# A change to a kernel

A Trainium2 kernel in Tile for eight cores. Each change is traced through the code before it is run; then its result is given, and at the end why.

## The inputs

From the reference program:

~~~python
D_MODEL = 1024
BATCH = 1
SEQ = 512
DEPTH = 2
MEM_LEN = 256
GRID_W = 64
CHUNK = 128
Q_BLOCK = 128
EPS = 1e-6
GM_GROUPS = 4
GM_GROUP_DIM = 128
GM_WIDTH = GM_GROUPS * GM_GROUP_DIM
HEAD_DIM = 64
N_Q_HEADS = 8
N_KV_HEADS = 2
Q_PER_KV = N_Q_HEADS // N_KV_HEADS
ATT_WIDTH = N_Q_HEADS * HEAD_DIM
KV_WIDTH = N_KV_HEADS * HEAD_DIM
ROPE_THETA = 10000.0
MIX_WIDTH = GM_WIDTH + ATT_WIDTH
IN_WIDTH = 2 * GM_WIDTH + ATT_WIDTH + 2 * KV_WIDTH
SPLITS = (GM_WIDTH, 2 * GM_WIDTH, 2 * GM_WIDTH + ATT_WIDTH, 2 * GM_WIDTH + ATT_WIDTH + KV_WIDTH)
X_HEADS = 4
X_HEAD_DIM = D_MODEL // X_HEADS
N_EXPERTS = 16
EC_FACTOR = 2
EXPERT_FF = 1024
kernel_name = 'hybrid_gmlp_gqa_ec_encoder'
_drawn_inputs = setup_float32
def setup_float32(seed: int = 0) -> dict:
    key = jax.random.key(0)
    ks = jax.random.split(key, 24)
    def nrm(k, shape, scale):
        return jax.random.normal(k, shape, jnp.float32) * scale
    def gain(k, shape):
        return 1.0 + 0.05 * jax.random.normal(k, shape, jnp.float32)
    L, D = DEPTH, D_MODEL
    return {
        'x': nrm(ks[0], (BATCH, SEQ, D), 1.0),
        'mem': nrm(ks[1], (BATCH, MEM_LEN, D), 1.0),
        'mix_norm_g': gain(ks[2], (L, D)),
        'w_in': nrm(ks[3], (L, D, IN_WIDTH), D ** -0.5),
        'gm_v_norm_g': gain(ks[4], (L, GM_WIDTH)),
        'gm_w_s': nrm(ks[5], (L, GM_GROUPS, CHUNK, CHUNK), CHUNK ** -0.5),
        'gm_b_s': gain(ks[6], (L, GM_GROUPS, CHUNK)),
        'q_norm_g': gain(ks[7], (L, HEAD_DIM)),
        'k_norm_g': gain(ks[8], (L, HEAD_DIM)),
        'branch_norm_g': gain(ks[9], (L, 2, GM_WIDTH)),
        'w_out': nrm(ks[10], (L, MIX_WIDTH, D), MIX_WIDTH ** -0.5),
        'xattn_norm_g': gain(ks[11], (L, D)),
        'mem_norm_g': gain(ks[12], (D,)),
        'xattn_w_q': nrm(ks[13], (L, D, D), D ** -0.5),
        'xattn_w_kv': nrm(ks[14], (L, D, 2 * D), D ** -0.5),
        'xattn_w_o': nrm(ks[15], (L, D, D), D ** -0.5),
        'ffn_norm_g': gain(ks[16], (L, D)),
        'w_router': nrm(ks[17], (L, D, N_EXPERTS), D ** -0.5),
        'w_gate': nrm(ks[18], (L, N_EXPERTS, D, EXPERT_FF), D ** -0.5),
        'w_up': nrm(ks[19], (L, N_EXPERTS, D, EXPERT_FF), D ** -0.5),
        'w_down': nrm(ks[20], (L, N_EXPERTS, EXPERT_FF, D), EXPERT_FF ** -0.5),
        'final_norm_g': gain(ks[21], (D,)),
    }
def setup_float32(seed=0):
    import zlib
    import numpy as np
    out = dict(_drawn_inputs(seed))
    spreads = {}
    factors = {'xattn_norm_g': 5.971, 'mem_norm_g': 5.861, 'ffn_norm_g': 2.703}
    for name, (base, spread) in spreads.items():
        noise = np.random.default_rng([zlib.crc32(name.encode()), seed]).standard_normal(out[name].shape)
        drawn = base * np.exp(spread * noise) if base else spread * noise
        out[name] = jnp.asarray(drawn.astype(out[name].dtype))
    for name, factor in factors.items():
        out[name] = (out[name] * factor).astype(out[name].dtype)
    return out
def setup_inputs():
    return {k: jnp.asarray(v).astype(jnp.bfloat16) for k, v in setup_float32(0).items()}
~~~

## The kernel

This version passes the check below. Parts that the changes do not touch are left out, as marked.

~~~python
import math
import numpy as np
import concourse.bass as bass
import concourse.tile as tile
from concourse import mybir
D = mybir.dt
F32, F16, BF, F32R = D.float32, D.float16, D.bfloat16, D.float32r
I32 = D.int32
A = mybir.ActivationFunctionType
O = mybir.AluOpType
AX = mybir.AxisListType
G = [list(range(8))]
EPS = 1e-6
P = 128
EXP_SET = "natural_log_exp_and_others"
def input_shard_spec():
    c = ("core_a", "core_b", "hbm")
    return {
        "x": (None, c, None),
        "gm_w_s": (None, None, "hbm", None),
        "gm_b_s": (None, None, "hbm"),
        "w_gate": (None, c, None, None),
        "w_up": (None, c, None, None),
        "w_down": (None, c, None, None),
    }
def _tables():
# ... lines 27 to 31 left out
    C = np.repeat(cs, 2, axis=1).T
    S = np.repeat(sn, 2, axis=1).T.copy()
    S[0::2] *= -1
    rope = np.concatenate([np.tile(C, (2, 1)), np.tile(S, (2, 1))], 1).astype(np.float32)
# ... lines 36 to 39 left out
    i2 = np.tile(np.eye(64, dtype=np.float32), (2, 1))
    u = np.tile(np.triu(np.ones((64, 64), np.float32), 1), (2, 1))
    it = np.tile(np.arange(64, dtype=np.float32), 2)[:, None]
    cst = np.concatenate([ident, perm, blk, i2, u, it], 1).astype(np.float32)
    return rope, cst
def kernel(tc, ins, outs):
# ... lines 46 to 49 left out
    V, S, T, Q = nc.vector, nc.scalar, nc.tensor, nc.sync
    st = {"set": None, "pre": None, "since": []}
    def nosync(frm, to):
        tc.add_manual_dep(frm.ins, to.ins.name, mybir.DependencyInfo(mybir.DependencyClass.NoSync, mybir.DependencyReason.DATA), reason="act table order")
    def use_set(name):
        if st["set"] == name:
            return
        p = S.preload_act_table_set(name)
        for i in st["since"]:
            nosync(p, i)
        if st["pre"] is not None:
            nosync(p, st["pre"])
        st.update(set=name, pre=p, since=[])
    def act(out, in_, func, **kw):
        need = {A.Ln: EXP_SET, A.Exp: EXP_SET, A.Gelu_apprx_tanh: "gelu_apprx_tanh_and_others", A.Silu: "silu_and_others"}.get(func)
        if need:
            use_set(need)
        i = S.activation(out, in_, func, **kw)
        if need:
            nosync(i, st["pre"])
            st["since"].append(i)
        return i
    def mm(out, lhsT, rhs, start, stop, skip=False, **kw):
        return T.matmul(out, lhsT, rhs, start=start, stop=stop, skip_group_check=skip, **kw)
# ... lines 74 to 79 left out
    ):
        pid = nc.partition_id()
        def ps(shape, dtype=F32):
            return pp.tile(shape, dtype, tag="ps", name="ps")
        def wk(shape, dtype, tag, bufs=1):
            return kp.tile(shape, dtype, tag=tag, name=tag, bufs=bufs)
# ... lines 86 to 88 left out
        cst = cp.tile([P, 513], F32, name="cst")
        rope = cp.tile([P, 2, 64], F32, name="rope")
        rope_src = rope_d[:, :].rearrange("p (a t) -> p a t", a=2)
        gls = [cp.tile([64, 128], BF, name=f"gl{i}") for i in range(3)]
        rows, nrow = {}, [0, 0, 0]
        def gload(name, i, n, eng, parts):
            rows[name] = (i, nrow[i])
            for lo, hi, c0, c1, src, v in parts:
                o = gls[i][nrow[i] + lo : nrow[i] + hi, c0:c1]
                eng.dma_start(out=o if v is None else o.rearrange(v[0], **v[1]), in_=src)
            nrow[i] += n
        def rowsof(ap):
            return ap.rearrange("l (c p) -> (l c) p", p=128)
        gload("mix", 0, 16, S, [(0, 16, 0, 128, rowsof(ins["mix_norm_g"][:, :]), None)])
        S.dma_start(out=cst[:], in_=cst_d[:, :])
        for nm, key in (("qn", "q_norm_g"), ("kn", "k_norm_g")):
            src = ins[key][:, :].unsqueeze(1).broadcast_to([2, 2, 64])
            gload(nm, 1, 2, S, [(0, 2, 0, 128, src, ("l (s p) -> l s p", {"s": 2}))])
        gp = nc.gpsimd
        gp.dma_start(out=rope[:], in_=rope_src[:, :, bass.ds(pid * 64, 64)])
        gload("mem", 1, 8, gp, [(0, 8, 0, 128, ins["mem_norm_g"][:].rearrange("(c p) -> c p", p=128), None)])
        gload("gv", 1, 8, gp, [(0, 8, 0, 128, rowsof(ins["gm_v_norm_g"][:, :]), None)])
        bn = ins["branch_norm_g"]
        gload("bg", 1, 8, gp, [(4 * l, 4 * l + 4, 0, 128, bn[l, 0, :].rearrange("(c p) -> c p", p=128), None) for l in range(2)])
        gload("ba", 1, 8, gp, [(4 * l, 4 * l + 4, 0, 128, bn[l, 1, :].rearrange("(s c p) -> c s p", s=2, p=64), ("c (s p) -> c s p", {"s": 2})) for l in range(2)])
        gload("xat", 2, 16, gp, [(0, 16, 0, 128, rowsof(ins["xattn_norm_g"][:, :]), None)])
        gload("ffn", 2, 16, gp, [(0, 16, 0, 128, rowsof(ins["ffn_norm_g"][:, :]), None)])
        gload("fin", 2, 8, gp, [(0, 8, 0, 128, ins["final_norm_g"][:].rearrange("(c p) -> c p", p=128), None)])
        NB = 5
        DEPTH = 4
        sent = []
        def wload(out, in_):
            i = Q.dma_start(out=out, in_=in_)
            if len(sent) >= DEPTH:
                tc.add_manual_dep(i.ins, sent[-DEPTH].ins.name, mybir.DependencyInfo(mybir.DependencyClass.Sync, mybir.DependencyReason.DATA), reason="bound the weight queue")
            sent.append(i)
        W, todo = {}, []
        def grab(src, n=1024):
            t = wp.tile([P, 8, 1024], BF, tag="w", name="w", bufs=NB)
            for k in range(8):
                wload(t[:, k, 0:n], src[:, k, :])
            return t
        def kp_(v):
            return v.rearrange("(k p) n -> p k n", p=128)
        def load_out(l):
            t = wp.tile([P, 8, 1024], BF, tag="w", name="w", bufs=NB)
            src = ins["w_out"][l]
            for k in range(4):
                wload(t[:, k, :], kp_(src)[:, k, :])
            v = src[512:1024, :].rearrange("(s c p) n -> s p c n", s=2, p=64)
            for s in range(2):
                for c in range(2):
                    wload(t[s * 64 : s * 64 + 64, 4 + 2 * c : 6 + 2 * c, :], v[s][:, 2 * c : 2 * c + 2, :])
            return t
        def load_kv(l):
            t = wp.tile([P, 8, 256], BF, tag="wkv", name="wkv", bufs=2)
            v = ins["xattn_w_kv"][l].rearrange("(k p) (s n) -> p k s n", p=128, s=2)
            for s in range(2):
                wload(t[:, :, s * 128 : s * 128 + 128], v[:, :, s, bass.ds(pid * 128, 128)])
            return t
        for l in range(2):
            todo += [
                (("qkv", l), lambda l=l: grab(kp_(ins["w_in"][l])[:, :, 1024:1792], n=768)),
                (("uv", l), lambda l=l: grab(kp_(ins["w_in"][l])[:, :, 0:1024])),
                (("out", l), lambda l=l: load_out(l)),
                (("q", l), lambda l=l: grab(kp_(ins["xattn_w_q"][l]))),
                (("o", l), lambda l=l: grab(kp_(ins["xattn_w_o"][l]))),
            ]
            for nm, e in (("w_gate", 0), ("w_up", 0), ("w_gate", 1), ("w_up", 1), ("w_down", 0), ("w_down", 1)):
                todo.append(((nm, e, l), lambda nm=nm, e=e, l=l: grab(kp_(ins[nm][l, e]))))
        def more(n=1):
            for _ in range(n):
                if todo:
                    key, f = todo.pop(0)
                    W[key] = f()
        more(2)
        mem_in = xp.tile([P, 2, 1024], BF, tag="x2", name="mem_in")
        wload(mem_in[:], ins["mem"][0].rearrange("(c p) f -> p c f", p=128))
        wkvs = [load_kv(0)]
        more(1)
        wkvs.append(load_kv(1))
        ws = wk([64, 8, 128], BF, "vp")
        gp.dma_start(out=ws[:], in_=ins["gm_w_s"][:, :, :, :].rearrange("l g i j -> i (l g) j"))
        bs = cp.tile([P, 8, 64], BF, name="bs")
        gp.dma_start(out=bs[:], in_=ins["gm_b_s"][:, :, :].rearrange("l g i -> (l g i)").unsqueeze(0).broadcast_to([P, 512]))
        wr = cp.tile([P, 16, 16], BF, name="wr")
        gp.dma_start(out=wr[:], in_=ins["w_router"][:, :, :].rearrange("l (k p) e -> p (l k) e", p=128))
        more(2)
        id32, blk32 = cst[:, 0:128], cst[:, 256:384]
        i2, upper, iota = cst[:, 384:448], cst[:, 448:512], cst[:, 512:513]
        def const(dtype, src, m, a, name, n=P):
            t = cp.tile([P, n], dtype, name=name)
            V.tensor_scalar(t[:], src[:, 0:n], m, a, op0=O.mult, op1=O.add)
            return t
        idbf = const(BF, id32, 1.0, 0.0, "idbf")
        o1024 = const(F32R, id32, 0.0, 1.0 / 1024, "o1024")
        o512 = const(F32R, id32, 0.0, 1.0 / 512, "o512")
        b64r = const(F32R, blk32, 1.0 / 64, 0.0, "b64r")
        eps = cp.tile([P, 1], F32, name="eps")
        V.memset(eps[:], EPS)
        xT = cp.tile([P, 8, 64], F32, name="xT")
        xps = ps([P, 8, 64], BF)
        for c in range(8):
            T.transpose(xps[:, c, :], x_in[:, c * 128 : c * 128 + 128], idbf[0:64, 0:64])
        V.tensor_copy(xT[:], xps[:])
        gT = [cp.tile([P, 64], F32, name=f"gT{i}") for i in range(3)]
        def gains(i):
            n = nrow[i]
            gps = ps([P, 64], BF)
            T.transpose(gps[:, 0:n], gls[i][0:n, :], idbf[0:n, 0:n])
            V.tensor_copy(gT[i][:, 0:n], gps[:, 0:n])
        gains(0)
        def gain(name, l, n):
            i, a = rows[name]
            return gT[i][:, a + l * n : a + l * n + n]
        def consts2():
            r = {}
            r["id16"] = const(F16, id32, 1.0, 0.0, "id16")
            r["blkb"] = const(BF, blk32, 1.0, 0.0, "blkb")
            r["halfb"] = const(BF, blk32, 0.5, 0.0, "halfb")
            r["upi"] = cp.tile([P, 64], I32, name="upi")
            V.tensor_copy(r["upi"][:], upper)
            r["ccon"] = cp.tile([P, 512], BF, name="ccon")
            for c in range(8):
                V.memset(r["ccon"][:, c * 64 : c * 64 + 64], c * 0.5)
            r["b1024"] = const(BF, id32, 0.0, 1.0 / 1024, "b1024")
            r["b512"] = const(BF, id32, 0.0, 1.0 / 512, "b512")
# ... lines 216 to 219 left out
            for i in range(8):
                T.transpose(wps[:, i, :], ws[:, i, :], idbf[0:64, 0:64])
            r["wst"] = cp.tile([P, 8, 64], BF, name="wst")
            V.tensor_copy(r["wst"][:], wps[:])
            return r
        km, vm = {}, {}
        ac = [xp.tile([P, 8], F32, name=f"ac{l}") for l in range(2)]
        def exchange(stream, *parts):
            outs_ = [p[0] for p in parts]
            with tc.collective(replica_groups=G, shared_outs=outs_, sems=len(parts), stream=stream) as cc:
                incs = [cc.remote_dma_broadcast_einops(dst, src, remote_sem=s_, **kw) for s_, (dst, src, kw) in zip(cc.sems, parts)]
                for s_, inc, dst in zip(cc.sems, incs, outs_):
                    cc.wait_inc(s_, inc, acquire=[dst])
        def rstd_of(pst, n, tag):
            ln = wk([P, n], F32, tag + "ln")
            act(ln[:], pst, A.Ln, bias=eps[:])
            rs = wk([P, n], F32, tag)
            act(rs[:], ln[:], A.Exp, scale=-0.5)
            return rs
        def col_stats(src, nch, ones):
            sq = wk([P, nch, 64], ones.dtype, "sq")
            S.activation(sq[:], src, A.Square)
            pst = ps([P, 64])
            for c in range(nch):
                mm(pst[:], ones[:], sq[:, c, :], c == 0, c == nch - 1)
            return pst
        def bc(ap, n):
            return ap.unsqueeze(1).broadcast_to([ap.shape[0], n, ap.shape[-1]])
        def gb(g, n=64):
            return g.unsqueeze(2).broadcast_to([g.shape[0], g.shape[1], n])
        def scaled(src, g, nch, ns, tag):
            if ns == 1:
                h = wk([P, nch, 64], F16, tag + "h")
                for a in range(0, nch, 4):
                    V.tensor_tensor(h[:, a : a + 4, :], src[:, a : a + 4, :], gb(g[:, a : a + 4]), op=O.mult)
                return [h]
            xg = wk([P, nch, 64], F32, "xg")
            hi = wk([P, nch, 64], F16, tag + "h")
            lo = wk([P, nch, 64], F16, tag + "l")
            for a in range(0, nch, 4):
                z = slice(a, a + 4)
                V.tensor_tensor(xg[:, z, :], src[:, z, :], gb(g[:, z]), op=O.mult)
                V.tensor_copy(hi[:, z, :], xg[:, z, :])
            for a in range(0, nch, 4):
                z = slice(a, a + 4)
                V.tensor_tensor(lo[:, z, :], xg[:, z, :], hi[:, z, :], op=O.subtract)
            return [hi, lo]
        def split2(src, shape, tag):
            hi, lo = wk(shape, F16, tag), wk(shape, F16, tag + "l")
            V.tensor_copy(hi[:], src)
            V.tensor_tensor(lo[:], src, hi[:], op=O.subtract)
            return [hi, lo]
        def proj(out, lhs, hs, nk=8):
            n = nk * len(hs)
            i = 0
            for h in hs:
                for k in range(nk):
                    mm(out, lhs(k), h[:, k, :], i == 0, i == n - 1)
                    i += 1
        def proj_bank(out, nm, lhs, hs, ks, off=0):
            n = len(hs) * nm * len(ks)
            i = 0
            for h in hs:
                for m in range(nm):
                    for k in ks:
                        mm(out[:, m, :], lhs(m, k), h[:, k - off, :], i == 0, i == n - 1, True)
                        i += 1
        def memory_norm():
            ss = wk([P, 2], F32, "mss")
            for c in range(2):
                junk = wk([P, 1024], F16, "sq")
                S.activation(junk[:], mem_in[:, c, :], A.Square, scale=1.0 / 32, accum_out=ss[:, c : c + 1])
            mcol = rstd_of(ss[:], 2, "mcol")
            mh = xp.tile([P, 2, 8, 256], F16, tag="x3", name="mh")
            g = gain("mem", 0, 8)
            for b in range(2):
                pt = ps([P, 4, 2, 128], BF)
# ... lines 297 to 299 left out
                        T.transpose(pt[:, f, c, :], mem_in[:, c, fc * 128 : fc * 128 + 128], idbf[:])
                ptv = pt[:].rearrange("p f c n -> p f (c n)")
                for f in range(4):
                    fc = b * 4 + f
                    S.activation(mh[:, 0, fc, :], ptv[:, f, :], A.Copy, scale=g[:, fc : fc + 1])
                    V.scalar_tensor_tensor(mh[:, 1, fc, :], ptv[:, f, :], g[:, fc : fc + 1], mh[:, 0, fc, :], op0=O.mult, op1=O.subtract)
            dm = wk([P, 2, 128], F32, "rz")
            for c in range(2):
                V.tensor_scalar(dm[:, c, :], id32, mcol[:, c : c + 1], None, op0=O.mult)
            return mh, dm, mcol
        def memory_row(mem):
            mh, dm, mcol = mem
            pb = ps([P, 256])
            mm(pb[:], C["one128"][:], dm[:].rearrange("p c t -> p (c t)"), True, True)
            mrs = cp.tile([P, 256], F32, name="mrs")
            S.copy(mrs[:], pb[:])
            return mh, mrs, mcol
        def memory_kv(l, wkv, mem):
            mh, mrs, mcol = mem
            nh = 2 if l == 0 else 1
            km[l] = [xp.tile([P, 8, 256], F16, tag=f"km{i}", name="km") for i in range(nh)]
            vm[l] = [xp.tile([P, 8, 2, 128], F16, tag=f"vm{i}", name="vm") for i in range(nh)]
# ... lines 322 to 342 left out
        def layer(l, mid):
            ns = 2 if l == 0 else 1
            AT = F32 if l == 0 else F16
# ... lines 346 to 359 left out
            def qk_norm(pq, n, g, tag):
# ... lines 361 to 371 left out
                act(ms[:], ms[:], A.Exp, scale=-0.5)
                t1 = wk([P, n, 64], F32, tag + "t1")
                V.tensor_tensor(t1[:], qg[:], bc(rope[:, 0, :], n), op=O.mult)
                t2 = wk([P, n, 64], F32, tag + "t2")
                V.tensor_tensor(t2[:], psw[:], bc(rope[:, 1, :], n), op=O.mult)
                V.tensor_tensor(t1[:], t1[:], t2[:], op=O.add)
                return t1, ms
            if l == 0:
                proj(pk[:, 0, :], lambda k: wA[:, k, 512:640], hs)
                proj(pvv[:], lambda k: wA[:, k, 640:768], hs)
                gains(1)
            t1, ms = qk_norm(pk[:], 1, gain("kn", l, 1), "k")
            vvs = wk([P, 64], AT, "vvs")
            V.tensor_tensor(vvs[:], pvv[:], rs[:], op=O.mult)
            kvs = wk([P, ns, 64], F16, "kvs")
            vva = xp.tile([P, 512], AT, tag="vva", name="vva")
            kva = [xp.tile([P, 512], F16, tag=f"kva{i}", name="kva") for i in range(ns)]
            if ns == 1:
                V.tensor_tensor(kvs[:], t1[:], ms[:], op=O.mult)
            else:
                V.tensor_tensor(t1[:], t1[:], ms[:], op=O.mult)
                V.tensor_copy(kvs[:, 0:1, :], t1[:])
                V.tensor_tensor(kvs[:, 1:2, :], t1[:], kvs[:, 0:1, :], op=O.subtract)
            gat = {"repeat": "R p f -> S p (R f)"}
            exchange("kv", (vva[:], vvs[:], gat), *[(kva[i][:], kvs[:, i, :], gat) for i in range(ns)])
            qf = []
            def do_q():
                pq = ps([P, 4, 64])
                for i in range(8 * ns):
                    for c in range(4):
                        for s in range(2):
                            k, a = i % 8, s * 256 + c * 64
                            mm(pq[s * 64 : s * 64 + 64, c, :], wA[:, k, a : a + 64], hs[i // 8][:, k, :], i == 0 and c == 0, i == 8 * ns - 1 and c == 3, True)
                t1, ms = qk_norm(pq[:], 4, gain("qn", l, 1), "q")
                qf.extend(wk([P, 4, 64], F16, f"qf{i}") for i in range(ns))
                if ns == 1:
                    V.tensor_tensor(qf[0][:], t1[:], ms[:], op=O.mult)
                else:
                    V.tensor_tensor(t1[:], t1[:], ms[:], op=O.mult)
                    V.tensor_copy(qf[0][:], t1[:])
                    V.tensor_tensor(qf[1][:], t1[:], qf[0][:], op=O.subtract)
            def do_uv():
                pgv = ps([P, 4, 64])
                proj_bank(pgv, 4, lambda m, k: wB[:, k, 512 + m * 128 : 640 + m * 128], hs, range(8))
                pgu = ps([P, 4, 64])
                proj_bank(pgu, 4, lambda m, k: wB[:, k, m * 128 : m * 128 + 128], hs, range(8))
                gv = wk([P, 4, 64], F32, "gv")
                V.tensor_tensor(gv[:], pgv[:], bc(rs[:], 4), op=O.mult)
                gu = wk([P, 4, 64], F32, "gu")
                V.tensor_tensor(gu[:], pgu[:], bc(rs[:], 4), op=O.mult)
                act(gv[:], gv[:], A.Gelu_apprx_tanh)
                act(gu[:], gu[:], A.Gelu_apprx_tanh)
                if l == 0:
                    C.update(consts2())
                    gains(2)
                pgs = col_stats(gv[:], 4, on512)
                rv = rstd_of(pgs[:], 64, "rsv")
                vn = wk([P, 4, 64], AT, "vn")
                V.tensor_tensor(vn[:], gv[:], bc(rv[:], 4), op=O.mult)
                va = xp.tile([P, 8, 256], AT, tag="x1", name="va")
                exchange("va", (va[:], vn[:].rearrange("p g t -> p (g t)"), {"repeat": "R p f -> S p R f"}))
                return va, gu
            if l == 0:
                do_q()
                va, gu = do_uv()
            else:
                va, gu = do_uv()
                do_q()
            more(2)
            mid(0)
            ka = kva
            idA = id32 if l == 0 else C["id16"][:]
            pvt = ps([P, 4, 128], AT)
            for j in range(4):
                T.transpose(pvt[:, j, :], vva[:, j * 128 : j * 128 + 128], idA)
            vo = [wk([P, 4, 128], AT, f"vo{kv}") for kv in range(2)]
            for kv in range(2):
                a, b = kv * 64, 64 - kv * 64
                V.tensor_scalar(vo[kv][:, :, b : b + 64], bc(id32[:, 0:64], 4), 0.0, 1.0, op0=O.mult, op1=O.add)
                V.tensor_copy(vo[kv][:, :, a : a + 64], pvt[:, :, a : a + 64])
            mx = wk([P, 4], BF, "mx")
            dg = wk([P, 4, 128], BF, "dg")
            pt = [wk([P, 4, 256], AT, f"pt{kv}") for kv in range(2)]
            for i in range(2):
                for kv in range(2):
                    h0 = kv * 64
                    sp = ps([P, 512])
                    mm(sp[:], qf[0][h0 : h0 + 64, 2 * i : 2 * i + 2, :], ka[0][h0 : h0 + 64, :], True, True)
                    ix = kv * 2 + i
                    V.tensor_reduce(mx[:, ix : ix + 1], sp[:], axis=AX.X, op=O.max)
                    V.tensor_scalar(dg[:, ix, :], idbf[:], mx[:, ix : ix + 1], None, op0=O.mult)
            for jp in range(2):
                for kv in range(2):
                    h0 = kv * 64
                    sT = ps([P, 2, 256])
                    for jj in range(2):
                        j = jp * 2 + jj
                        for n, (ki, qi) in enumerate(((0, 0), (0, 1), (1, 0))[: 2 * ns - 1]):
                            mm(sT[:, jj, :], ka[ki][h0 : h0 + 64, j * 128 : j * 128 + 128], qf[qi][h0 : h0 + 64, :, :], jj == 0 and n == 0, False, True)
                    for jj in range(2):
                        for i in range(2):
                            mm(sT[:, jj, i * 128 : i * 128 + 128], C["negb"][:], dg[:, kv * 2 + i, :], False, jj == 1 and i == 1, True)
                    act(pt[kv][:, jp * 2 : jp * 2 + 2, :], sT[:], A.Exp, scale=0.125)
            mid(1)
            vp = wk([P, 4, 2, 64], AT, "vp")
            V.tensor_copy(vp[:].rearrange("p g r t -> p r g t"), va[:, bass.ds((pid // 2) * 2, 2), :].rearrange("p r (g t) -> p r g t", g=4))
            pv2 = ps([P, 4, 128], AT)
            for g in range(4):
                T.transpose(pv2[:, g, :], vp[:, g, :, :], idA)
            vs = [wk([P, 4, 128], F16, f"vtk{i}") for i in range(ns)]
            V.tensor_copy(vs[0][:], pv2[:])
# ... lines 483 to 485 left out
            for g in range(4):
                for i, v in enumerate(vs):
                    mm(pmx[:, g, :], v[:, g, :], C["wst"][:, l * 4 + g, :], i == 0, i == ns - 1)
            gm = wk([P, 4, 64], F32, "gm")
            V.tensor_tensor(gm[:], pmx[:], gb(gain("gv", l, 4)), op=O.mult)
            V.tensor_tensor(gm[:], gm[:], bs[:, l * 4 : l * 4 + 4, :], op=O.add)
            V.tensor_tensor(gm[:], gm[:], gu[:], op=O.mult)
            po = [ps([P, 256]) for _ in range(2)]
            for kv in range(2):
                for j in range(4):
                    mm(po[kv][:], vo[kv][:, j, :], pt[kv][:, j, :], j == 0, j == 3)
            rz = wk([P, 256], F32, "rz")
            for kv in range(2):
                a, b = kv * 64, 64 - kv * 64
                act(rz[a : a + 64, :], po[kv][b : b + 64, :], A.Ln)
            act(rz[:], rz[:], A.Exp, scale=-1.0)
            at = wk([P, 4, 64], F32, "at")
            for kv in range(2):
                a = kv * 64
                V.tensor_tensor(at[a : a + 64].rearrange("p c t -> p (c t)"), po[kv][a : a + 64, :], rz[a : a + 64, :], op=O.mult)
            def branch(src, g, k0, tag):
                pb = col_stats(src[:], 4, on512)
                hb = scaled(src, g, 4, ns, "mg" + tag)
                rb = rstd_of(pb[:], 64, "rb" + tag)
                pw = ps([P, 8, 64])
                proj_bank(pw, 8, lambda m, k: W["out", l][:, k, m * 128 : m * 128 + 128], hb, range(k0, k0 + 4), off=k0)
                u = wk([P, 8, 64], F32, "xg")
                V.tensor_tensor(u[:], pw[:], bc(rb[:], 8), op=O.mult)
                V.tensor_tensor(xT[:], xT[:], u[:], op=O.add)
            branch(gm, gain("bg", l, 4), 0, "g")
            branch(at, gain("ba", l, 4), 4, "a")
            more()
            hs = scaled(xT, gain("xat", l, 8), 8, ns, "h")
            pq2 = ps([P, 8, 64])
            if l == 0:
                pst = col_stats(xT[:], 8, on1024)
            proj_bank(pq2, 8, lambda m, k: W["q", l][:, k, m * 128 : m * 128 + 128], hs, range(8))
            if l == 1:
                pst = col_stats(xT[:], 8, on1024)
            rs = rstd_of(pst[:], 64, "rsx")
            more()
            if ns == 1:
                q2 = [wk([P, 8, 64], F16, "q2")]
                V.tensor_tensor(q2[0][:], pq2[:], bc(rs[:], 8), op=O.mult)
            else:
                q32 = wk([P, 8, 64], F32, "xg")
                V.tensor_tensor(q32[:], pq2[:], bc(rs[:], 8), op=O.mult)
                q2 = split2(q32[:], [P, 8, 64], "q2")
            psx = ps([P, 2, 256])
# ... lines 535 to 568 left out
            for vi, pi in prods:
                for h in range(4):
                    for dh in range(2):
                        for kc in range(2):
                            n += 1
                            mm(po2[:, h, dh, :], vm[l][vi][:, 2 * h + dh, kc, :], px[pi][:, kc, h * 64 : h * 64 + 64], n == 1, n == 16 * len(prods), True)
            rz2 = wk([P, 4, 64], F32, "rz")
            act(rz2[:], psm[:].rearrange("p (h t) -> p h t", h=4), A.Ln)
            act(rz2[:], rz2[:], A.Exp, scale=-1.0)
            rzb = rz2[:].unsqueeze(2).broadcast_to([P, 4, 2, 64])
            if l == 0:
                o32 = wk([P, 4, 2, 64], F32, "xg")
                V.tensor_tensor(o32[:], po2[:], rzb, op=O.mult)
                oxv = split2(o32[:].rearrange("p h d t -> p (h d) t"), [P, 8, 64], "ox")
            else:
                ox = wk([P, 4, 2, 64], F16, "ox")
                V.tensor_tensor(ox[:], po2[:], rzb, op=O.mult)
                oxv = [ox[:].rearrange("p h d t -> p (h d) t")]
            pwo = ps([P, 8, 64])
            proj_bank(pwo, 8, lambda m, k: W["o", l][:, k, m * 128 : m * 128 + 128], oxv, range(8))
            V.tensor_tensor(xT[:], xT[:], pwo[:], op=O.add)
            more()
            def token_stats(lo):
                pcol = ps([P, 2])
                if lo:
                    sqb = wk([P, 8, 64], BF, "sq")
                    S.activation(sqb[:], xT[:], A.Square)
                    for k in range(8):
                        for o in range(2):
                            mm(pcol[o * 64 : o * 64 + 64, :], sqb[:, k, :], C["b1024"][:, 0:2], k == 0, k == 7)
                else:
                    sqd = wk([P, 8, 128], F32R, "pt1")
                    S.activation(sqd[:, :, 0:64], xT[:], A.Square)
                    gp.tensor_tensor(sqd[:, :, 64:128], xT[:], xT[:], op=O.mult)
                    for k in range(8):
                        mm(pcol[:], sqd[:, k, :], o1024[:, 0:2], k == 0, k == 7)
                return rstd_of(pcol[:, 0:1], 1, "rst")
            def token_major(h, dtype, rcol, idt, tag, after=(), pdt=F16):
                pht = [ps([64, 512], pdt) for _ in range(2)]
                for c in range(8):
                    T.transpose(pht[c // 4][:, c % 4 * 128 : c % 4 * 128 + 128], h[:, c, :], idt)
                ht = [wk([64, 512], dtype, tag + str(n)) for n in range(2)]
                i = [
                    V.tensor_scalar(ht[0][:], pht[0][:], rcol[0:64, :], None, op0=O.mult),
                    S.activation(ht[1][:], pht[1][:], A.Copy, scale=rcol[0:64, :]),
                ]
                for a, b in zip(i, after):
                    nosync(a, b)
                return ht
            TS["stats"], TS["major"] = token_stats, token_major
            hs = scaled(xT, gain("ffn", l, 8), 8, 2, "h")
            plg = ps([P, 16])
            def logits(i):
                for k in range(8):
                    for o in range(2):
                        mm(plg[o * 64 : o * 64 + 64, :], hs[i][:, k, :], wr[:, l * 8 + k, :], k == 0 and i == 0, k == 7 and i == 1)
            logits(0)
            rcol = token_stats(l == 1)
            logits(1)
            nmx = wk([P, 1], F32, "nmx")
            V.tensor_reduce(nmx[:], plg[:], axis=AX.X, op=O.max, negate=True)
            V.tensor_tensor(nmx[:], nmx[:], rcol[:], op=O.mult)
            ex = wk([P, 16], F32, "ex")
            sm = wk([P, 1], F32, "sm")
            a_ex = act(ex[:], plg[:], A.Exp, scale=rcol[:], bias=nmx[:], accum_out=sm[:])
            V.reciprocal(sm[:], sm[:])
            af = wk([P, 8], F32, f"af{l}")
            ev = ex[:].rearrange("p (s e) -> p e s", e=2)
            for o in range(2):
                V.tensor_scalar(af[o * 64 : o * 64 + 64, :], ev[o * 64 : o * 64 + 64, o, :], sm[o * 64 : o * 64 + 64, :], None, op0=O.mult)
            a_af = V.tensor_scalar(af[:].bitcast(I32), af[:].bitcast(I32), -2, None, op0=O.bitwise_and)
            exchange("ac", (ac[l][:], af[:], {"rearrange": "R p S -> S p R"}))
            ht = token_major(hs[0], F16, rcol, C["id16"][:], "ht", (a_af, a_ex))
            ha = xp.tile([P, 2, 4, 512], F16, tag="x2", name="ha")
            exchange("ha", *[(ha[:, n], ht[n][:], {"repeat": "R (j p) f -> S (R p) j f", "sizes": {"j": 4, "p": 16}}) for n in range(2)])
            mid(2)
            acl = ac[l]
            da = wk([P, 8, 64], F32, "qg")
            V.tensor_tensor(da[:], bc(i2, 8), gb(acl[:]), op=O.mult)
            par = ps([P, 512])
            mm(par[:], blk32, da[:].rearrange("p r t -> p (r t)"), True, True)
            ar = wk([P, 512], F32, "qt1")
            S.copy(ar[:], par[:])
            up = wk([P, 8], F32, "up")
            V.tensor_scalar(up[:].bitcast(I32), acl[:].bitcast(I32), 1, None, op0=O.bitwise_or)
            thr = wk([P, 8, 64], F32, "qt2")
            V.tensor_tensor(thr[:].bitcast(I32), gb(acl[:]).bitcast(I32), bc(C["upi"][:], 8), op=O.bitwise_or)
            prk = ps([P, 512])
            mm(prk[:], C["blkb"][:], C["ccon"][:], True, False, True)
            gd = wk([P, 512], BF, "gd")
            V.tensor_tensor(gd[:], ar[:], thr[:].rearrange("p r t -> p (r t)"), op=O.is_lt)
            mm(prk[:], C["blkb"][:], gd[:], False, False, True)
            for n in range(7):
                R = 7 - n
# ... lines 663 to 665 left out
                R = n
# ... lines 667 to 694 left out
            for e in range(2):
                wg, wu = W["w_gate", e, l], W["w_up", e, l]
                xe = [xs[:, :, e * 64 : e * 64 + 64]]
                pg = ps([P, 8, 64])
                proj_bank(pg, 8, lambda m, k: wg[:, k, m * 128 : m * 128 + 128], xe, range(8))
                act(sl[:], pg[:], A.Silu)
                for b in range(2):
                    pu = ps([P, 4, 64])
                    proj_bank(pu, 4, lambda m, k: wu[:, k, (4 * b + m) * 128 : (4 * b + m) * 128 + 128], xe, range(8))
                    V.tensor_tensor(z[:, 4 * b : 4 * b + 4, e * 64 : e * 64 + 64], sl[:, 4 * b : 4 * b + 4, :], pu[:], op=O.mult)
                more(2)
            pa = xp.tile([P, 8, 512], F16, tag="x1", name="pa")
            pt_ = xp.tile([P, 8, 8, 64], F16, tag="x3", name="pt_")
            pav = pa[:].rearrange("p s f -> p (s f)")
            ptv = pt_[:].rearrange("p s c t -> p (s c t)")
            pieces = []
            ya = wk([P, 4, 256], F16, "pt0")
            for c0, c1 in ((0, 4), (4, 6), (6, 8)):
                nch = c1 - c0
                src = ptv[:, c0 * 512 : c1 * 512]
                dst = pav[:, c0 * 512 : c1 * 512].rearrange("p (s f) -> p s f", s=8)
                pieces.append((dst, src, {"rearrange": "R p (S f) -> S p R f"}, c0, nch))
                sv = src.rearrange("p (s c t) -> p s c t", s=8, c=nch)
                for b in range(c0 // 2, c1 // 2):
                    py = ps([P, 256])
                    for k in range(8):
                        for e in range(2):
                            mm(py[e * 64 : e * 64 + 64, :], z[:, k, e * 64 : e * 64 + 64], W["w_down", e, l][:, k, b * 256 : b * 256 + 256], k == 0, k == 7)
                    y = ya[:, b, :]
                    if b % 2 == 0:
                        V.tensor_scalar(y, py[:], gate[:], None, op0=O.mult)
                    else:
                        S.activation(y, py[:], A.Copy, scale=gate[:])
                    for i in range(2):
                        c = 2 * b + i
                        pc = ps([P, 512])
                        mm(pc[:], y[:, i * 128 : i * 128 + 128], dt4, True, True)
                        (V.tensor_copy if i == 0 else S.copy)(sv[:, :, c - c0, :], pc[:].rearrange("p (s t) -> p s t", s=8))
            more(2)
            exchange("pa", *[p[:3] for p in pieces])
            for dst, src, kw, c0, nch in pieces:
                psum = ps([P, nch, 64])
                for R in range(8):
                    mm(psum[:], C["id16"][:], dst[:, R, :], R == 0, R == 7)
                V.tensor_tensor(xT[:, c0 : c0 + nch, :], xT[:, c0 : c0 + nch, :], psum[:], op=O.add)
        C, TS, M = {}, {}, {}
        def mid0(i):
            if i == 0:
                M["m"] = memory_norm()
            if i == 1:
                M["m"] = memory_row(M["m"])
                memory_kv(0, wkvs[0], M["m"])
            if i == 2:
                memory_kv(1, wkvs[1], M["m"])
# ... lines 749 to 756 left out
        oa = wp.tile([64, 2, 8, 512], BF, tag="w", name="w", bufs=NB)
# ... lines 758 to 761 left out
~~~

## The check

Each version is built for the chip and then run in the instruction-level simulator with its race detector on. The run must end, and the outputs must be finite and agree with the reference within bounds. A version can fail by a data race, a semaphore race, a deadlock, NaN or inf, wrong values, a read of memory that it has not written, or a refusal by the build. The simulator fills memory that was never written with NaN and refuses most reads of bytes that still belong to an earlier tile. Tile gives a tile its slot at its first write; tiles of one tag take their slots in the order in which the code first writes them, while other ready work may be reordered; a deadlock over slots is found when the kernel is built.

## Change 1, to the kernel above

~~~diff
--- before.py
+++ after.py
@@ -117,8 +117,11 @@
         NB = 5
         DEPTH = 4
         sent = []
+        hold = []
         def wload(out, in_):
             i = Q.dma_start(out=out, in_=in_)
+            while hold:
+                tc.add_manual_dep(i.ins, hold.pop().ins.name, mybir.DependencyInfo(mybir.DependencyClass.Sync, mybir.DependencyReason.DATA), reason="let the exchange go first")
             if len(sent) >= DEPTH:
                 tc.add_manual_dep(i.ins, sent[-DEPTH].ins.name, mybir.DependencyInfo(mybir.DependencyClass.Sync, mybir.DependencyReason.DATA), reason="bound the weight queue")
             sent.append(i)
@@ -127,6 +130,11 @@
             t = wp.tile([P, 8, 1024], BF, tag="w", name="w", bufs=NB)
             for k in range(8):
                 wload(t[:, k, 0:n], src[:, k, :])
+            return t
+        def grab_cols(src):
+            t = wp.tile([P, 8, 1024], BF, tag="w", name="w", bufs=NB)
+            for b in range(4):
+                wload(t[:, :, b * 256 : b * 256 + 256], src[:, :, b * 256 : b * 256 + 256])
             return t
         def kp_(v):
             return v.rearrange("(k p) n -> p k n", p=128)
@@ -155,24 +163,27 @@
                 (("o", l), lambda l=l: grab(kp_(ins["xattn_w_o"][l]))),
             ]
             for nm, e in (("w_gate", 0), ("w_up", 0), ("w_gate", 1), ("w_up", 1), ("w_down", 0), ("w_down", 1)):
-                todo.append(((nm, e, l), lambda nm=nm, e=e, l=l: grab(kp_(ins[nm][l, e]))))
-        def more(n=1):
+                todo.append(((nm, e, l), lambda nm=nm, e=e, l=l: (grab_cols if nm == "w_down" else grab)(kp_(ins[nm][l, e]))))
+        def more(n=1, after=None):
+            if after is not None and todo:
+                hold.append(after)
             for _ in range(n):
                 if todo:
                     key, f = todo.pop(0)
                     W[key] = f()
-        more(2)
+        more(1)
         mem_in = xp.tile([P, 2, 1024], BF, tag="x2", name="mem_in")
         wload(mem_in[:], ins["mem"][0].rearrange("(c p) f -> p c f", p=128))
+        more(1)
+        ws = wk([64, 8, 128], BF, "vp")
+        wload(ws[:], ins["gm_w_s"][:, :, :, :].rearrange("l g i j -> i (l g) j"))
+        bs = cp.tile([P, 8, 64], BF, name="bs")
+        wload(bs[:], ins["gm_b_s"][:, :, :].rearrange("l g i -> (l g i)").unsqueeze(0).broadcast_to([P, 512]))
         wkvs = [load_kv(0)]
         more(1)
+        wr = cp.tile([P, 16, 16], BF, name="wr")
+        wload(wr[:], ins["w_router"][:, :, :].rearrange("l (k p) e -> p (l k) e", p=128))
         wkvs.append(load_kv(1))
-        ws = wk([64, 8, 128], BF, "vp")
-        gp.dma_start(out=ws[:], in_=ins["gm_w_s"][:, :, :, :].rearrange("l g i j -> i (l g) j"))
-        bs = cp.tile([P, 8, 64], BF, name="bs")
-        gp.dma_start(out=bs[:], in_=ins["gm_b_s"][:, :, :].rearrange("l g i -> (l g i)").unsqueeze(0).broadcast_to([P, 512]))
-        wr = cp.tile([P, 16, 16], BF, name="wr")
-        gp.dma_start(out=wr[:], in_=ins["w_router"][:, :, :].rearrange("l (k p) e -> p (l k) e", p=128))
         more(2)
         id32, blk32 = cst[:, 0:128], cst[:, 256:384]
         i2, upper, iota = cst[:, 384:448], cst[:, 448:512], cst[:, 512:513]
@@ -206,6 +217,9 @@
             r["id16"] = const(F16, id32, 1.0, 0.0, "id16")
             r["blkb"] = const(BF, blk32, 1.0, 0.0, "blkb")
             r["halfb"] = const(BF, blk32, 0.5, 0.0, "halfb")
+            r["fold"] = cp.tile([P, 128], F32, name="fold")
+            for o in range(2):
+                V.tensor_copy(r["fold"][:, o * 64 : o * 64 + 64], i2)
             r["upi"] = cp.tile([P, 64], I32, name="upi")
             V.tensor_copy(r["upi"][:], upper)
             r["ccon"] = cp.tile([P, 512], BF, name="ccon")
@@ -303,7 +317,7 @@
                     fc = b * 4 + f
                     S.activation(mh[:, 0, fc, :], ptv[:, f, :], A.Copy, scale=g[:, fc : fc + 1])
                     V.scalar_tensor_tensor(mh[:, 1, fc, :], ptv[:, f, :], g[:, fc : fc + 1], mh[:, 0, fc, :], op0=O.mult, op1=O.subtract)
-            dm = wk([P, 2, 128], F32, "rz")
+            dm = wk([P, 2, 128], F32, "gd")
             for c in range(2):
                 V.tensor_scalar(dm[:, c, :], id32, mcol[:, c : c + 1], None, op0=O.mult)
             return mh, dm, mcol
@@ -387,13 +401,17 @@
             vva = xp.tile([P, 512], AT, tag="vva", name="vva")
             kva = [xp.tile([P, 512], F16, tag=f"kva{i}", name="kva") for i in range(ns)]
             if ns == 1:
-                V.tensor_tensor(kvs[:], t1[:], ms[:], op=O.mult)
+                kv_last = V.tensor_tensor(kvs[:], t1[:], ms[:], op=O.mult)
             else:
                 V.tensor_tensor(t1[:], t1[:], ms[:], op=O.mult)
                 V.tensor_copy(kvs[:, 0:1, :], t1[:])
                 V.tensor_tensor(kvs[:, 1:2, :], t1[:], kvs[:, 0:1, :], op=O.subtract)
             gat = {"repeat": "R p f -> S p (R f)"}
             exchange("kv", (vva[:], vvs[:], gat), *[(kva[i][:], kvs[:, i, :], gat) for i in range(ns)])
+            if l == 0:
+                mid(0)
+            else:
+                more(2, after=kv_last)
             qf = []
             def do_q():
                 pq = ps([P, 4, 64])
@@ -438,7 +456,6 @@
                 va, gu = do_uv()
                 do_q()
             more(2)
-            mid(0)
             ka = kva
             idA = id32 if l == 0 else C["id16"][:]
             pvt = ps([P, 4, 128], AT)
@@ -472,7 +489,6 @@
                         for i in range(2):
                             mm(sT[:, jj, i * 128 : i * 128 + 128], C["negb"][:], dg[:, kv * 2 + i, :], False, jj == 1 and i == 1, True)
                     act(pt[kv][:, jp * 2 : jp * 2 + 2, :], sT[:], A.Exp, scale=0.125)
-            mid(1)
             vp = wk([P, 4, 2, 64], AT, "vp")
             V.tensor_copy(vp[:].rearrange("p g r t -> p r g t"), va[:, bass.ds((pid // 2) * 2, 2), :].rearrange("p r (g t) -> p r g t", g=4))
             pv2 = ps([P, 4, 128], AT)
@@ -509,11 +525,19 @@
                 rb = rstd_of(pb[:], 64, "rb" + tag)
                 pw = ps([P, 8, 64])
                 proj_bank(pw, 8, lambda m, k: W["out", l][:, k, m * 128 : m * 128 + 128], hb, range(k0, k0 + 4), off=k0)
-                u = wk([P, 8, 64], F32, "xg")
-                V.tensor_tensor(u[:], pw[:], bc(rb[:], 8), op=O.mult)
-                V.tensor_tensor(xT[:], xT[:], u[:], op=O.add)
-            branch(gm, gain("bg", l, 4), 0, "g")
-            branch(at, gain("ba", l, 4), 4, "a")
+                return pw, rb
+            def residual(pw, rb):
+                for a in range(0, 8, 4):
+                    z4 = slice(a, a + 4)
+                    u = wk([P, 4, 64], F32, "gm" if a else "rz")
+                    V.tensor_tensor(u[:], pw[:, z4, :], bc(rb[:], 4), op=O.mult)
+                    V.tensor_tensor(xT[:, z4, :], xT[:, z4, :], u[:], op=O.add)
+            bg_ = branch(gm, gain("bg", l, 4), 0, "g")
+            ba_ = branch(at, gain("ba", l, 4), 4, "a")
+            if l == 0:
+                mid(1)
+            residual(*bg_)
+            residual(*ba_)
             more()
             hs = scaled(xT, gain("xat", l, 8), 8, ns, "h")
             pq2 = ps([P, 8, 64])
@@ -587,7 +611,6 @@
             pwo = ps([P, 8, 64])
             proj_bank(pwo, 8, lambda m, k: W["o", l][:, k, m * 128 : m * 128 + 128], oxv, range(8))
             V.tensor_tensor(xT[:], xT[:], pwo[:], op=O.add)
-            more()
             def token_stats(lo):
                 pcol = ps([P, 2])
                 if lo:
@@ -597,11 +620,14 @@
                         for o in range(2):
                             mm(pcol[o * 64 : o * 64 + 64, :], sqb[:, k, :], C["b1024"][:, 0:2], k == 0, k == 7)
                 else:
-                    sqd = wk([P, 8, 128], F32R, "pt1")
-                    S.activation(sqd[:, :, 0:64], xT[:], A.Square)
-                    gp.tensor_tensor(sqd[:, :, 64:128], xT[:], xT[:], op=O.mult)
-                    for k in range(8):
-                        mm(pcol[:], sqd[:, k, :], o1024[:, 0:2], k == 0, k == 7)
+                    sqf = wk([P, 8, 64], F32R, "sq")
+                    S.activation(sqf[:], xT[:], A.Square)
+                    pp2 = ps([P, 2])
+                    for k in range(4):
+                        mm(pp2[:], sqf[:, 2 * k : 2 * k + 2, :], o1024[:, 0:2], k == 0, k == 3)
+                    half = wk([P, 2], F32, "half")
+                    V.tensor_copy(half[:], pp2[:])
+                    mm(pcol[:], C["fold"][:], half[:], True, True)
                 return rstd_of(pcol[:, 0:1], 1, "rst")
             def token_major(h, dtype, rcol, idt, tag, after=(), pdt=F16):
                 pht = [ps([64, 512], pdt) for _ in range(2)]
@@ -637,6 +663,7 @@
             for o in range(2):
                 V.tensor_scalar(af[o * 64 : o * 64 + 64, :], ev[o * 64 : o * 64 + 64, o, :], sm[o * 64 : o * 64 + 64, :], None, op0=O.mult)
             a_af = V.tensor_scalar(af[:].bitcast(I32), af[:].bitcast(I32), -2, None, op0=O.bitwise_and)
+            more(1, after=a_af)
             exchange("ac", (ac[l][:], af[:], {"rearrange": "R p S -> S p R"}))
             ht = token_major(hs[0], F16, rcol, C["id16"][:], "ht", (a_af, a_ex))
             ha = xp.tile([P, 2, 4, 512], F16, tag="x2", name="ha")
@@ -707,30 +734,33 @@
             pt_ = xp.tile([P, 8, 8, 64], F16, tag="x3", name="pt_")
             pav = pa[:].rearrange("p s f -> p (s f)")
             ptv = pt_[:].rearrange("p s c t -> p (s c t)")
-            pieces = []
             ya = wk([P, 4, 256], F16, "pt0")
+            pieces, home = [], {}
             for c0, c1 in ((0, 4), (4, 6), (6, 8)):
-                nch = c1 - c0
                 src = ptv[:, c0 * 512 : c1 * 512]
                 dst = pav[:, c0 * 512 : c1 * 512].rearrange("p (s f) -> p s f", s=8)
-                pieces.append((dst, src, {"rearrange": "R p (S f) -> S p R f"}, c0, nch))
-                sv = src.rearrange("p (s c t) -> p s c t", s=8, c=nch)
-                for b in range(c0 // 2, c1 // 2):
-                    py = ps([P, 256])
-                    for k in range(8):
-                        for e in range(2):
-                            mm(py[e * 64 : e * 64 + 64, :], z[:, k, e * 64 : e * 64 + 64], W["w_down", e, l][:, k, b * 256 : b * 256 + 256], k == 0, k == 7)
-                    y = ya[:, b, :]
-                    if b % 2 == 0:
-                        V.tensor_scalar(y, py[:], gate[:], None, op0=O.mult)
-                    else:
-                        S.activation(y, py[:], A.Copy, scale=gate[:])
-                    for i in range(2):
-                        c = 2 * b + i
-                        pc = ps([P, 512])
-                        mm(pc[:], y[:, i * 128 : i * 128 + 128], dt4, True, True)
-                        (V.tensor_copy if i == 0 else S.copy)(sv[:, :, c - c0, :], pc[:].rearrange("p (s t) -> p s t", s=8))
-            more(2)
+                pieces.append((dst, src, {"rearrange": "R p (S f) -> S p R f"}, c0, c1 - c0))
+                for c in range(c0, c1):
+                    home[c] = src.rearrange("p (s c t) -> p s c t", s=8, c=c1 - c0)[:, :, c - c0, :]
+            def down(b):
+                py = ps([P, 256])
+                for k in range(8):
+                    for e in range(2):
+                        mm(py[e * 64 : e * 64 + 64, :], z[:, k, e * 64 : e * 64 + 64], W["w_down", e, l][:, k, b * 256 : b * 256 + 256], k == 0, k == 7)
+                if b % 2 == 0:
+                    V.tensor_scalar(ya[:, b, :], py[:], gate[:], None, op0=O.mult)
+                else:
+                    S.activation(ya[:, b, :], py[:], A.Copy, scale=gate[:])
+            def combine(b):
+                for i in range(2):
+                    pc = ps([P, 512])
+                    mm(pc[:], ya[:, b, i * 128 : i * 128 + 128], dt4, True, True)
+                    (V.tensor_copy if i == 0 else S.copy)(home[2 * b + i], pc[:].rearrange("p (s t) -> p s t", s=8))
+            down(0)
+            for b in range(1, 4):
+                down(b)
+                combine(b - 1)
+            combine(3)
             exchange("pa", *[p[:3] for p in pieces])
             for dst, src, kw, c0, nch in pieces:
                 psum = ps([P, nch, 64])
~~~

### Trace

1. The diff, in order.
 - `hold`, `wload`: the next weight DMA gets a Sync dependency on a held instruction.
 - `grab_cols`: tag "w", four DMAs of 256 columns.
 - `todo`, `more`: `w_down` uses `grab_cols`; `more` takes `after`.
 - Prologue: `ws` (tag "vp"), `bs`, `wr` move from the gpsimd queue to `wload`; loads reordered.
 - `consts2`: new `fold` [128,128] F32.
 - `dm`: tag "rz" becomes "gd".
 - `kv_last`; `mid(0)` or `more(2, after=kv_last)` after the "kv" exchange.
 - Old `mid(0)` and `mid(1)` calls removed.
 - `branch` returns `pw, rb`; `residual` uses tags "rz" and "gm"; `mid(1)` sits between.
 - `more()` after `pwo` removed; `token_stats` rewritten, tags "sq" and "half".
 - `more(1, after=a_af)` before the "ac" exchange.
 - `down`/`combine` pipelined; the `more(2)` after them removed.

2. Does every weight exist under its key before its read? `todo` numbers layer 0 as 0 to 10 (qkv, uv, out, q, o, gate0, up0, gate1, up1, down0, down1) and layer 1 as 11 to 21. The prologue does 1+1+1+2 = 5 loads, 0 to 4. Layer 0: after uv and q, 5 and 6; after `residual`, 7; after `pq2`, 8; at `a_af`, 9; e=0 loads 10, 11; e=1 loads 12, 13. `w_down` 9 and 10 exist before `down(0)`. Layer 1 starts with 11, 12 and 13 present (qkv, uv, out). At the kv exchange come 14, 15; after uv and q, 16, 17; then 18, 19; at `a_af`, 20; e=0 loads 21. No lookup misses.

3. Does a load wait on a slot whose last reader is traced later? NB = 5, so load n takes over the slot of an earlier load that has been released, that of n-5 where they are released in order. 5,6 follow qkv and uv, both read by `do_q`/`do_uv`. 7 follows out, read by both branches. 8 follows q, 9 follows o, read at `pwo`. 10,11 follow gate0, up0 of e=0; 12,13 follow gate1, up1. 14,15 follow the two `w_down` tiles of layer 0, read in `down`. 16,17 follow 11 and 12, in whichever order those are released; 18 follows out; 19 follows q; 20 follows o; 21 follows 16. `oa` follows 17, read at e=0. Each predecessor's last read precedes, so the weight slots close.

4. Can the held dependency make a cycle? `add_manual_dep(i.ins, hold.pop().ins.name, ...)` has the form of the existing call, where `i` waits on `sent[-DEPTH]`. In layer 0, load 9 waits on `a_af`. `a_af` needs `af`, `ex`, `plg`, `xT`, thus `pwo` with load 4 and `wr`, all earlier on the sync queue. In layer 1, load 14 waits on `kv_last`, which needs `t1`, `ms` and load 11; load 20 waits on `a_af`, needing loads up to 15. No later load feeds a held instruction. `kv_last` is assigned when `ns == 1`, which is l = 1, the branch that uses it. `todo` is non-empty at every hold, so none is left stale. The waiting DMA is on SP, and nothing V needs queues behind it.

5. Prologue DMAs. All three are bf16 to bf16, with no transpose or accumulate, so the sync queue may carry them: for plain loads like these the Trainium skill ties only cast and accumulate to the gpsimd path. Descriptors: `wr` has 128 partitions times 16 runs, over 16 engines 128 each, far below 65,535. `ws` in "vp" is read in `consts2` before layer 0's `vp`, so the tag order stands. Tile orders `bs` and `wr` against their readers.

6. `grab_cols`: b = 0 covers columns 0 to 255, b = 3 covers 768 to 1023, for all 8 k. The full tile is written; `down(b)` reads columns b*256 to b*256+255.

7. `mid(0)` earlier. `memory_norm` needs `gain("mem", ...)`, in `gls[1]`; `gains(1)` is called in layer 0 before `qk_norm` for k, so `gT[1]` is written. `mem_in`, `idbf`, `eps` are earlier. Its PSUM tiles are evacuated within the call. `mh` (tag "x3") lives until `mid(2)`, before `pt_`.

8. `dm` now lives from `mid(0)` to `memory_row` in `mid(1)`. Would something between take its slot? `gd` is written after `mid(2)`; "rz", written in between, is now free. Size [128,2,128] F32 is 1024 bytes, the same as `gd` [128,512] BF. The printed code has no other "gd"; memory_kv, qk_norm and some of consts2 are left out.

9. `mid(1)` after the branches: `C["one128"]` must exist; `C.update(consts2())` ran in `do_uv`, ahead of both the old and new place. `km[0]`, `vm[0]` are then written before the cross attention. Two `pw` tiles, one 2 KiB bank each, stay live across `memory_kv`. Could a full "ps" pool lock up? `residual` needs only `pw`, `rb`, `xT` and tags "rz", "gm", no PSUM tile, so it can run and free both banks whatever `memory_kv` holds. No cycle.

10. `residual`: a=0 uses tag "rz", a=4 "gm", each [128,4,64] F32 = 1024 bytes, the size of `rz` and `gm`. `gm`'s last readers, `col_stats` and `scaled`, are in the first branch; `rz`'s reader is `at`. Four chunks run in order and xT gains both branches over channels 0-3 and 4-7. `rbg` and `rba` are distinct tags. The second branch does not read xT, so deferral changes no value. Both updates precede `scaled(xT, ...)`.

11. In l = 1 the mid(0) and mid(1) calls vanish. The function passed there is in left-out lines 749 to 756; the printed `mid0` shows work for one layer's memory only, and `mid(2)` still serves `memory_kv(1)`.

12. `token_stats(False)`: `lhsT = sqf[:, 2k:2k+2, :]` is [128, 128], both F32R operands as before, output `pp2` [128,2]. Row o*64+t holds the sum over chunks 2k+o, k = 0..3, divided by 1024. `fold[p, m]` is 1 when p%64 == m%64, from `i2`. The product gives row m: half[m%64] + half[m%64+64], all eight chunks, in both halves, as the old version gave. F32 on F32 is a pairing already used with `blk32`. `fold` is written in `consts2`, before the first stats. `half` is fully written by `tensor_copy` from PSUM. `sqf` is 2048 bytes, fitting "sq". `plg`'s open group is in another bank, so the `start` in `pp2` and `pcol` does not clear its bits.

13. `down`/`combine`: order down(0), down(1), combine(0), down(2), combine(1), down(3), combine(2), combine(3). `home[c]` for c=5 lies in piece (4,6), inner index 1; for c=7 in (6,8), index 1. All eight are written before `exchange("pa")`. Tuples keep `c0, nch` = `c0, c1-c0`. `py`'s halves are in different quadrants, each with its own start at k=0.

14. Space: `fold` adds 512 bytes per partition and `half` a few; the total cannot be formed from the printed lines.

15. Weighing: keys, slots, holds, tags and arithmetic close. The riskiest new access is the pair of `pw` banks held over `mid(1)`, closed by `residual` needing no new PSUM tile. A pass is the forecast; what remains is the unseen `memory_kv` and the space total.

Verdict before the run: it passes the check (chance of passing: 86 in 100).

### Result

The version passed the check.

## Why change 1 passed

A near version deadlocked:

~~~text
concourse.bass_interp.DeadlockException: Deadlock detected!
Tile rz_854 (needed by I-855, InstActivation from kernel.py::67) is waiting for a slot of tag 'rz' (without tag= or offset=, a tile's tag is its name) of pool 'work' (bufs=1); all of that tag's slots are held by rz_368.
Tile w_1118 (needed by I-1119, InstDMACopy from kernel.py::122) is waiting for a slot of tag 'w' (without tag= or offset=, a tile's tag is its name) of pool 'wts' (bufs=5); all of that tag's slots are held by w_165, w_179, w_188, w_723, w_732.
If the tiles on a line above must be live at the same time, raise bufs= for their tag or give some of them another tag.
[cut]
~~~

From that version to this one:

~~~diff
--- before.py
+++ after.py
@@ -318,5 +318,5 @@
                     S.activation(mh[:, 0, fc, :], ptv[:, f, :], A.Copy, scale=g[:, fc : fc + 1])
                     V.scalar_tensor_tensor(mh[:, 1, fc, :], ptv[:, f, :], g[:, fc : fc + 1], mh[:, 0, fc, :], op0=O.mult, op1=O.subtract)
-            dm = wk([P, 2, 128], F32, "rz")
+            dm = wk([P, 2, 128], F32, "gd")
             for c in range(2):
                 V.tensor_scalar(dm[:, c, :], id32, mcol[:, c : c + 1], None, op0=O.mult)
~~~

The easiest place to break is `dm`. `memory_norm` writes it at `mid(0)`, now right after the "kv" exchange, and `memory_row` reads it at `mid(1)`, now after both branches. Between them the attention code writes `rz = wk([P, 256], F32, "rz")`, whose pool slot is bufs=1.

In the near version `dm` carried tag "rz". The message has `rz_854`, needed by an activation, waiting on the slot held by `rz_368`; only `dm`'s tag differs between the two versions, so `rz_368` is `dm`, and `rz_854`, first written by the activation in `act`, is the attention's `rz`. The slot frees only after `mm(pb[:], C["one128"][:], dm[:]...)`, whose `pb` is a "ps" tile first written after the `pw` tiles. The second `pw` needs `at`, hence `rz`: a cycle. The waiting `w_1118` is likely load 7, which needs the slot of `W["out", 0]`, read by those branches.

The deciding rule, from the message and the stated slot rule: tiles sharing a one-slot tag must not have overlapping lives when the later one is needed to release the earlier.

`dm = wk([P, 2, 128], F32, "gd")` keeps it right. The only other printed "gd" tile is written after `mid(2)`, and both take 1024 bytes. Before the change, "rz" was safe because `mid(1)` came before `rz` was written. The near fault is found while building, so nothing reached a chip.

The trace in hindsight. The forecast was right. Step 8 decided it: `dm` lives from `mid(0)` to `mid(1)`, "rz" is written between, and the only other printed "gd" tile after `mid(2)`. It did not follow the cycle that the old tag would make, and step 15 ranked the two `pw` banks as riskier.

Step 4 is false in "nothing V needs queues behind it": V's `tensor_scalar` on `py` needs loads 9 and 10, at and behind the held DMA. The true fact is that no held instruction needs a load at or behind the DMA that waits for it.

Step 11 is false in "one layer's memory only": the printed `mid0` makes the keys and values of both layers, `memory_kv(0, ...)` at 1 and `memory_kv(1, ...)` at 2. That is why layer 1 needs no memory work at its own `mid(0)` and `mid(1)`.

Steps 7, 8, 9 and 11 lean partly on left-out lines (`memory_norm`, `memory_kv`, the layer-1 callback); step 14 left the space total open. The pass settles the slot, PSUM-count and space doubts for the build.

To carry over. When a change moves a tile's reader past other code, list every tile of the same one-slot tag first written between its write and its new last read, and check whether that reader depends on any of them.
